# A change to a kernel

A Trainium2 kernel in raw Bass. Each change is traced through the code before it is run; then its result is given, and at the end why.

## The inputs

From the reference program:

~~~python
D_MODEL = 2048
BATCH = 1
SEQ = 256
DEPTH = 1
N_HEADS = 16
QK_NOPE_DIM = 128
QK_ROPE_DIM = 64
V_HEAD_DIM = 128
Q_LORA_RANK = 768
KV_LORA_RANK = 512
CONV_CHANNELS = D_MODEL
CONV_WIDTH = 31
CONV_PAD = CONV_WIDTH // 2
D_FF = 5632
ROPE_THETA = 10000.0
NORM_EPS = 1e-6
Q_BLOCK = 128
POS_OFFSET_MAX = 1024
COLS_CONV = 2 * CONV_CHANNELS
COLS_QDOWN = Q_LORA_RANK
COLS_KVDOWN = KV_LORA_RANK
COLS_KROPE = QK_ROPE_DIM
COLS_GATE_CONV = D_MODEL
COLS_GATE_MLA = D_MODEL
IN_COLS = COLS_CONV + COLS_QDOWN + COLS_KVDOWN + COLS_KROPE + COLS_GATE_CONV + COLS_GATE_MLA
IN_SPLITS = list(np.cumsum([COLS_CONV, COLS_QDOWN, COLS_KVDOWN, COLS_KROPE, COLS_GATE_CONV]).tolist())
kernel_name = "hybrid_conformer_mla_gated_encoder"
~~~

The reference program's inputs, by name, type and shape:

~~~text
x: float32 [1, 256, 2048]
positions: int32 [1, 256]
ffn1_norm_g: float32 [1, 2048]
ffn1_w_gate: float32 [1, 2048, 5632]
ffn1_w_up: float32 [1, 2048, 5632]
ffn1_w_down: float32 [1, 5632, 2048]
mix_norm_g: float32 [1, 2048]
w_in: float32 [1, 2048, 9536]
conv_w_dw: float32 [1, 31, 2048]
conv_b_dw: float32 [1, 2048]
conv_ln_g: float32 [1, 2048]
conv_ln_b: float32 [1, 2048]
conv_w_pw_out: float32 [1, 2048, 2048]
mla_q_norm_g: float32 [1, 768]
mla_w_uq: float32 [1, 768, 3072]
mla_kv_norm_g: float32 [1, 512]
mla_w_ukv: float32 [1, 512, 4096]
mla_w_o: float32 [1, 2048, 2048]
w_out: float32 [1, 2048, 2048]
ffn2_norm_g: float32 [1, 2048]
ffn2_w_gate: float32 [1, 2048, 5632]
ffn2_w_up: float32 [1, 2048, 5632]
ffn2_w_down: float32 [1, 5632, 2048]
final_norm_g: float32 [2048]
~~~

## The kernel

This version passes the check below. Parts that the changes do not touch are left out, as marked.

~~~python
from contextlib import ExitStack
import numpy as np
import concourse.bass as bass
from concourse import mybir
F32 = mybir.dt.float32
F32R = mybir.dt.float32r
I32 = mybir.dt.int32
ALU = mybir.AluOpType
ACT = mybir.ActivationFunctionType
AX = mybir.AxisListType
P = 128
T = 256
D = 2048
KT = D // P
D_FF = 5632
FT = D_FF // P
N_HEADS = 16
PAIRS = N_HEADS // 2
ROPE = 64
KV_RANK = 512
Q_RANK = 768
KVT = KV_RANK // P
QT = Q_RANK // P
TAPS = 31
PAD = TAPS // 2
HEAD_DIM = P + ROPE
SOFTMAX_SCALE = float(HEAD_DIM) ** -0.5
EPS = 1e-6
WIDE = 512
DEEP = 2
# ... lines 31 to 36 stand in the diff
class Group:
    def __init__(self, kind, stage, i, width, deep, u0):
        self.kind, self.stage, self.i, self.width, self.deep, self.u0 = kind, stage, i, width, deep, u0
        self.n = deep // DEEP
        self.last = u0 + self.n - 1
# ... lines 42 to 45 left out
        self.turns = 0
class Turn:
    def __init__(self, hi_before, lo_before, hi, lo):
        self.hi_before, self.lo_before, self.hi, self.lo = hi_before, lo_before, hi, lo
ON_ACT = ("gate", "glu_gate", "sig_conv", "sig_mla")
TURNS = {"up": (2, 1, 1), "resid": (2, 2, 2), "glu": (2, 1, 0), "kv": (2, 2, 2), "q1": (2, 2, 2),
# ... lines 52 to 54 left out
class Plan:
    def __init__(self):
        self.groups, self.turns, self.units = [], [], []
# ... lines 58 to 87 left out
        self.mean_turn = self.more_turns(1, 1, 0)
        self.var_turn = self.more_turns(1, 0, 1)
# ... lines 90 to 107 left out
    def add(self, kind, stage, i, width, deep):
# ... lines 109 to 114 left out
        if kind in TURNS:
            n, hi, lo = TURNS[kind]
# ... lines 117 to 131 left out
    def at(self, name):
        return self.stage(name)[0].u0
def encoder(nc, streams, xt_in, x_in, pos_in, gains_in, final_in, taps_in, const_in, freq_in, out):
    plan = Plan()
    groups, turns, units = plan.groups, plan.turns, plan.units
    n_units = len(units)
    H0 = plan.heads
    M0 = plan.at("mla_out")
    with ExitStack() as ctx:
        def sb(name, shape, dt=F32, stack=ctx):
            return stack.enter_context(nc.sbuf_tensor(name, shape, dt))
        def sem(name):
            return ctx.enter_context(nc.semaphore(name))
        raw = sb("raw", [P, SLOTS, UNIT])
        w_hi = sb("w_hi", [P, SLOTS, UNIT], F32R)
        w_lo = sb("w_lo", [P, SLOTS, UNIT], F32R)
# ... lines 148 to 167 left out
        outs = ExitStack()
        probs = sb("probs", [P, 2, 2 * T], F32, outs)
        probs_t = sb("probs_t", [P, 2, 2 * T], F32, outs)
        outs.close()
        outs = ExitStack()
        angle = sb("angle", [P, 2, 2, ROPE], F32, outs)
        laps = sb("laps", [P, 2, 2, ROPE], F32, outs)
        outs.close()
# ... lines 176 to 181 stand in the diff
        hidden = sb("hidden", [P, FT, 2, T], F32R, outs)
        final_gain = sb("final_gain", [P, D], F32, outs)
        outs.close()
        outs = ExitStack()
        x0_squares = sb("x0_squares", [P, 2, D], F32, outs)
        sb("before_xt", [P, FT * 2 * T - KT * T - 2 * D], F32, outs)
        xt = sb("xt", [P, KT, T], F32, outs)
        outs.close()
        padded = sb("padded", [P, KT, T + 2 * PAD])
        conv = padded[:, :, PAD:PAD + T]
        sb("before_attn", [P, 32])
        outs = ExitStack()
        attn = sb("attn", [P, KT, 2, T], F32R, outs)
        outs.close()
        outs = ExitStack()
        q_rope = sb("q_rope", [P, PAIRS, 4, T], F32, outs)
        outs.close()
        conv_acc = q_rope[:, 4:8, 1, :]
        conv_prod = (q_rope[:, 4:8, 2, :], q_rope[:, 4:8, 3, :])
        merged = sb("merged", [P, KT, 2, T], F32R)
        sig_conv = sb("sig_conv", [P, 2, D])
        outs = ExitStack()
        cq_raw = sb("cq_raw", [P, 2, Q_RANK], F32, outs)
        kr = sb("kr", [P, 2, ROPE], F32, outs)
        kr_cos = sb("kr_cos", [P, 2, ROPE], F32, outs)
        kr_sin = sb("kr_sin", [P, 2, ROPE], F32, outs)
        k_rot = sb("k_rot", [P, 2, 2, ROPE], F32, outs)
        outs.close()
# ... lines 210 to 216 stand in the diff
        ln_rstd = sb("ln_rstd", [P, T], F32, outs)
        outs.close()
        c_kv = sb("c_kv", [P, KVT, 2, T], F32R)
        c_q = sb("c_q", [P, QT, 2, T], F32R)
# ... lines 221 to 224 left out
        averager = sb("averager", [P, P])
        gain = {}
        at = 0
        for name, n in (("ffn1", KT), ("mix", KT), ("ffn2", KT), ("ln_g", KT), ("ln_b", KT), ("q", QT), ("kv", KVT)):
            gain[name] = gains[:, at:at + n, :]
            at += n
        bank = [ctx.enter_context(nc.psum_tensor(f"bank{n}", [P, WIDE], F32)) for n in range(6)]
# ... lines 232 to 238 stand in the diff
        xt_loaded = [sem(f"xt_loaded{j}") for j in range(KT // DEEP)]
        gains_loaded = sem("gains_loaded")
        x_loaded = sem("x_loaded")
        small_loaded = sem("small_loaded")
        final_loaded = sem("final_loaded")
        hi_ready = sem("hi_ready")
        lo_ready = sem("lo_ready")
        unit_used = sem("unit_used")
# ... lines 247 to 249 left out
        turn_hi = sem("turn_hi")
# ... lines 251 to 260 left out
        xt_hi = sem("xt_hi")
        xt_lo = sem("xt_lo")
# ... lines 263 to 268 left out
        tap_done = sem("tap_done")
# ... lines 270 to 281 left out
        head_hi = sem("head_hi")
        head_lo = sem("head_lo")
        channels_summed = sem("channels_summed")
        centered = sem("centered")
        ln_squared = sem("ln_squared")
# ... lines 287 to 297 left out
        def banks(g):
            return bank[2 * g.pair], bank[2 * g.pair + 1]
        def columns_of(g):
            return slice(WIDE * g.i, WIDE * (g.i + 1))
        def freed(g):
            return (by_act, g.act_before + 2) if g.kind in ON_ACT else (by_dve, g.dve_before + 2)
        def turn_freed(n):
            t = turns[n]
            return (turn_lo, t.lo_before + t.lo) if t.lo else (turn_hi, t.hi_before + t.hi)
# ... lines 307 to 310 left out
        NEXT_GAIN = {"ffn1_down": "mix", "w_out": "ffn2"}
        FACTOR = {"ffn1_down": 0.5, "w_out": 1.0, "ffn2_down": 0.5}
        KV_END, Q_END = plan.stage("latents")[0].last, plan.stage("latents")[2].last
        MIX_END = plan.stage("ffn1_down")[-1].last
        FFN2_END = plan.stage("w_out")[-1].last
        D1 = plan.at("ffn1_down")
        TAIL = n_units - SLOTS
# ... lines 318 to 326 stand in the diff
            n = int(0.85 * max(0, min(u, QR0) - CONV0)) + max(0, u - H0 - 4)
            open_groups = sum(u >= g.last + 7 for g in plan.stage("conv_in") if g.kind == "glu")
            return min(n, TAPS * open_groups, N_TAPS)
        def by_scalar(t):
# ... lines 331 to 338 left out
        def _(sp):
            def load(u):
                stage, at, n = units[u]
                if u >= SLOTS:
                    sp.wait_ge(lo_ready, u + 1 - SLOTS)
                sp.dma_start(raw[:, u % SLOTS, 0:n], streams[stage][at, :, 0:n]).then_inc(raw_loaded[u % SLOTS], 16)
# ... lines 345 to 358 stand in the diff
            sp.dma_start(pos_i[:, :], pos_in).then_inc(small_loaded, 16)
            for u in range(KT // DEEP, n_units):
                if u == plan.at("ffn2_up") + 8:
                    sp.wait_ge(unit_used, plan.at("ffn2_up"))
                    sp.dma_start(final_gain[:, :], final_in).then_inc(final_loaded, 16)
                load(u)
                if X0_AT - 4 <= u < X0_AT:
                    cols = slice(WIDE * (u - X0_AT + 4), WIDE * (u - X0_AT + 5))
                    sp.dma_start(x[:, :, cols], x_in[:, :, cols]).then_inc(x_loaded, 16)
            sp.wait_ge(out_by_dve, 1)
            sp.dma_start(out[:, 0, 0:HALF], x[:, 0, 0:HALF]).then_inc(stored, 16)
            sp.wait_ge(out_by_act, 1)
            sp.dma_start(out[:, 0, HALF:D], x[:, 0, HALF:D]).then_inc(stored, 16)
            for n in range(2):
                cols = slice(BY_DVE // 2 * n, BY_DVE // 2 * (n + 1))
                sp.wait_ge(out_by_dve, n + 2)
                sp.dma_start(out[:, 1, cols], x[:, 1, cols]).then_inc(stored, 16)
            sp.wait_ge(stored, 80)
        @block.scalar
        def _(act):
            def round_unit(u):
                n = units[u][2]
                j = u % SLOTS
                act.wait_ge(raw_loaded[j], 16 * (u // SLOTS + 1))
                if u >= SLOTS:
                    act.wait_ge(unit_used, u + 1 - SLOTS)
                act.activation(w_hi[:, j, 0:n], raw[:, j, 0:n], ACT.Copy).then_inc(hi_ready, 1)
# ... lines 386 to 391 stand in the diff
                    act.wait_ge(squared, squares[0] - kept)
                squares[0] += 1
                act.activation(dst, src, ACT.Square, accum_out=acc).then_inc(squared, 1)
            def finish(n):
                g = groups[n]
                cols = columns_of(g)
                if g.kind in ("gate", "glu_gate"):
                    func = ACT.Silu if g.kind == "gate" else ACT.Sigmoid
                    act.wait_ge(unit_used, g.last + 1)
# ... lines 401 to 404 left out
                    for tt in range(2):
                        act.activation(opened[:, tt, :], banks(g)[tt][:, :], func,
                                       scale=rstd[:, tt:tt + 1]).then_inc(by_act, 1)
                elif g.kind in ("sig_conv", "sig_mla"):
                    dst = sig_conv if g.kind == "sig_conv" else sig_mla
                    act.wait_ge(unit_used, g.last + 1)
# ... lines 411 to 413 left out
                    for tt in range(2):
                        act.activation(dst[:, tt, cols], banks(g)[tt][:, :], ACT.Sigmoid,
                                       scale=rstd[:, tt:tt + 1]).then_inc(by_act, 1)
# ... lines 417 to 429 left out
            def take_turns(n):
                g = groups[n]
                for b in range(g.turns):
# ... lines 433 to 436 left out
                    if g.kind in ("up", "merge"):
                        dst = hidden if g.kind == "up" else merged
                        act.activation(dst[:, k:k + 2, 0, :], pair, ACT.Copy).then_inc(turn_hi, 1)
                    elif g.kind in ("resid", "kv", "q1"):
                        dst, col = {"kv": (c_kv, "kv"), "q1": (c_q, "q"), "resid": (h, NEXT_GAIN.get(g.stage))}[g.kind]
                        for r in range(2):
                            act.activation(dst[:, k + r, 0, :], pair[:, r, :], ACT.Copy,
                                           scale=gain[col][:, k + r, :]).then_inc(turn_hi, 1)
                    elif g.kind == "glu":
                        act.activation(conv[:, k:k + 2, :], pair, ACT.Copy).then_inc(turn_hi, 1)
                    elif g.kind == "qrope":
                        act.activation(q_rope[:, k:k + 2, 0, :], pair, ACT.Copy).then_inc(turn_hi, 1)
            def take_late_turns():
                act.wait_ge(turned, plan.q_turn + 1)
                for r in range(2):
                    act.activation(c_q[:, 4 + r, 0, :], turned_bank[plan.q_turn % 2][:, r * T:(r + 1) * T], ACT.Copy,
                                   scale=gain["q"][:, 4 + r, :]).then_inc(turn_hi, 1)
# ... lines 454 to 456 left out
                for j in range(2):
                    rows = slice(ROPE * j, ROPE * (j + 1))
                    act.activation(k_rope[rows, j, :], t[rows, 0:T], ACT.Copy).then_inc(turn_hi, 1)
            def make_tap(n):
# ... lines 461 to 478 left out
                for r in range(4):
                    m = 4 * i + r
                    act.activation(conv_prod[made % 2][:, r, :], padded[:, m, t:t + T], ACT.Copy,
                                   scale=taps[:, m, t:t + 1]).then_inc(tap_made, 1)
# ... lines 483 to 489 left out
            def attend_scale(p):
                for j in range(2):
                    act.wait_ge(inv_ready, 2 * p + j + 1)
                    for q in range(2):
                        cols = slice(q * T, (q + 1) * T)
                        act.activation(probs[:, j, cols], probs[:, j, cols], ACT.Copy,
                                       scale=row_inv[:, j, q:q + 1]).then_inc(probs_ready, 1)
            def attend_turn(p):
                for j in range(2):
                    n = plan.probs_turn + 2 * p + j
                    act.wait_ge(turned, n + 1)
                    act.activation(probs_t[:, j, :], turned_bank[n % 2][:, :], ACT.Copy).then_inc(turn_hi, 1)
            def attend_out(p):
# ... lines 503 to 505 left out
                for j in range(2):
                    act.activation(attn[:, 2 * p + j, 0, :], out_bank[:, j * T:(j + 1) * T], ACT.Copy).then_inc(head_hi, 1)
            def keep_keys(s):
                act.wait_ge(unit_used, H0 + 4 * s + 3)
                if s:
                    act.wait_ge(scores_ready, 2 * s)
                act.activation(k_nope[:, :, :].rearrange("p j t -> p (j t)"), k_bank[:, :], ACT.Copy).then_inc(k_copied, 1)
            def keep_values(s):
                act.wait_ge(unit_used, H0 + 4 * s + 4)
                if s > 1:
                    act.wait_ge(value_summed, s - 1)
                act.activation(value[:, s % 2, :, :].rearrange("p k d -> p (k d)"), v_bank[:, :],
                               ACT.Copy).then_inc(v_copied, 1)
            def keep_mean():
                act.wait_ge(turned, plan.mean_turn + 1)
                act.activation(ln_mean[:, :], turned_bank[plan.mean_turn % 2][:, 0:T], ACT.Copy).then_inc(turn_hi, 1)
            def deviate(i):
                act.wait_ge(centered, i + 1)
                act.activation(ln_squares[:, 4 * i:4 * i + 4, :], conv[:, 4 * i:4 * i + 4, :],
                               ACT.Square).then_inc(ln_squared, 1)
            def ln_take_root():
                t = turns[plan.var_turn]
                act.wait_ge(turn_lo, t.lo_before + t.lo)
                act.activation(ln_root[:, :], ln_var[:, :], ACT.Sqrt).then_inc(ln_rooted, 1)
            def open_channels(n):
# ... lines 531 to 533 left out
                for r in range(2):
                    k = 2 * n + r
                    act.activation(active[:, k % 4, :], conv[:, k, :], ACT.Silu, scale=gain["ln_g"][:, k, :],
                                   bias=gain["ln_b"][:, k, :]).then_inc(ln_opened, 1)
            act.wait_ge(table_input, 1)
            act.activation(table[:, :], total[:, :], ACT.Copy).then_inc(table_loaded, 1)
            for u in range(n_units):
# ... lines 541 to 558 stand in the diff
                elif u - AHEAD + 1 in plan.ends and plan.ends[u - AHEAD + 1]:
                    finish(plan.ends[u - AHEAD + 1])
                if u - AHEAD in plan.turn_at:
                    take_turns(plan.turn_at[u - AHEAD])
                if u - AHEAD == Q_END + LATE_TURN_AFTER:
# ... lines 564 to 584 left out
                if part == 2 and 0 <= s < PAIRS:
                    keep_keys(s)
                if part == 3 and 0 <= s < PAIRS:
                    keep_values(s)
                if part == 3 and 1 <= s <= PAIRS:
# ... lines 590 to 598 stand in the diff
                    open_channels(u - LN_OPEN)
                if u == n_units - SLOTS:
                    act.wait_ge(table_loaded, 1)
                    act.wait_ge(small_loaded, 64)
                    act.activation(table[:, :], identity[:, 0:2], ACT.Sqrt).then_inc(table_loaded, 1)
            g = groups[-1]
            for tt in range(2):
                act.wait_ge(by_dve, g.dve_before + tt + 1)
                square(prod[:, tt, :], opened[:, tt, :], sums[:, STAT["final"], tt, g.i:g.i + 1])
# ... lines 608 to 611 left out
                cols = slice((HALF, BY_DVE)[tt], D)
                act.activation(x[:, tt, cols], x[:, tt, cols], ACT.Copy, scale=rstd[:, tt:tt + 1]).then_inc(out_by_act, 1)
# ... lines 614 to 616 left out
        def _(pe):
            def multiply(dst, fixed, moving, first, last):
                fixed_hi, fixed_lo = fixed
                moving_hi, moving_lo = moving
                pe.matmul(dst, fixed_hi, moving_hi, start=first, stop=False)
                pe.matmul(dst, fixed_hi, moving_lo, start=False, stop=False)
                return pe.matmul(dst, fixed_lo, moving_hi, start=False, stop=last)
            def turn(n, src, first_column):
                if n > 1:
                    pe.wait_ge(*turn_freed(n - 2))
                for r in range(2):
                    for tt in range(2):
                        c = first_column + r * P
                        last = pe.transpose(turned_bank[n % 2][:, r * T + tt * P:r * T + (tt + 1) * P],
                                            src[:, tt, c:c + P], identity[:, :])
                last.then_inc(turned, 1)
            def turn_group(n):
# ... lines 634 to 646 left out
                src = {"up": prod, "glu": prod, "kv": prod, "qrope": prod, "resid": x, "q1": cq_raw,
# ... lines 648 to 650 left out
            def late_turns():
# ... lines 652 to 656 left out
                for tt in range(2):
                    last = pe.transpose(turned_bank[n % 2][:, tt * P:(tt + 1) * P],
                                        k_rot[:, tt, :, :].rearrange("p d c -> p (d c)"), identity[:, :])
                last.then_inc(turned, 1)
# ... lines 661 to 667 left out
            def wait_banks(n):
# ... lines 669 to 672 left out
                elif n == plan.first_mla + 1:
                    pe.wait_ge(v_copied, PAIRS)
                    pe.wait_ge(head_hi, N_HEADS)
                    pe.wait_ge(head_lo, N_HEADS)
                elif n == plan.first_mla + 2:
                    pe.wait_ge(exp_ready, 2 * N_HEADS)
                elif n > 2:
                    pe.wait_ge(*freed(groups[n - 3]))
            def wait_stationary(g, k):
                if g.stage == "ffn1_up":
                    pe.wait_ge(xt_lo, k + 2)
                elif g.stage in ("ffn1_down", "ffn2_down"):
                    pe.wait_ge(turn_lo, low_turned(g.stage[:4] + "_up", ("up",), k))
                elif g.stage == "conv_in":
                    pe.wait_ge(turn_lo, low_turned("ffn1_down", ("resid",), k))
                elif g.stage == "q_rope":
                    t = turns[plan.q_turn]
                    pe.wait_ge(turn_lo, t.lo_before + t.lo)
                elif g.stage == "mla_out":
                    pe.wait_ge(head_lo, k + 2)
                elif g.stage == "conv_out":
                    pe.wait_ge(ln_lo, k // 2 + 1)
                elif g.stage == "w_out":
                    pe.wait_ge(turn_lo, low_turned("conv_out", ("merge",), k))
                elif g.stage == "ffn2_up":
                    pe.wait_ge(turn_lo, low_turned("w_out", ("resid",), k))
# ... lines 699 to 719 stand in the diff
                    tokens = slice(tt * P, (tt + 1) * P)
                    for u in range(TAIL, n_units):
                        if tt == 0:
                            pe.wait_ge(lo_ready, u + 1)
                        for r in range(DEEP):
                            k = DEEP * (u - g.u0) + r
                            cols = slice(r * WIDE, (r + 1) * WIDE)
                            last = multiply(banks(g)[tt][:, :], (hidden[:, k, 0, tokens], hidden[:, k, 1, tokens]),
                                            (w_hi[:, u % SLOTS, cols], w_lo[:, u % SLOTS, cols]), False, k == g.deep - 1)
                        if tt == 1:
                            last.then_inc(unit_used, 1)
                    if tt == 0:
                        last.then_inc(first_tile_done, 1)
            def attend_scores(p):
# ... lines 734 to 736 left out
                pe.wait_ge(turn_hi, turns[g.turn + p % 4 // 2].hi_before + 1)
# ... lines 738 to 741 left out
                for j in range(2):
                    for q in range(2):
                        cols = slice(q * P, (q + 1) * P)
                        dst = scores[j][:, q * T:(q + 1) * T]
                        pe.matmul(dst, q_nope[:, j, cols], k_nope[:, j, :], start=True, stop=False)
                        last = pe.matmul(dst, q_rope[:, p, 0, cols], k_rope[:, j, :], start=False, stop=True)
                    last.then_inc(scores_ready, 1)
            def attend_turn(p):
                for j in range(2):
# ... lines 751 to 753 left out
                    for q in range(2):
                        for k in range(2):
                            last = pe.transpose(turned_bank[n % 2][:, k * T + q * P:k * T + (q + 1) * P],
                                                probs[:, j, q * T + k * P:q * T + (k + 1) * P], identity[:, :])
                    last.then_inc(turned, 1)
            def attend_values(p):
                pe.wait_ge(v_copied, p + 1)
                if p:
                    pe.wait_ge(head_hi, 2 * p)
# ... lines 763 to 766 left out
                pe.wait_ge(turn_hi, t.hi_before + 1)
                for j in range(2):
                    for k in range(2):
                        last = pe.matmul(out_bank[:, j * T:(j + 1) * T], value[:, p % 2, k, j * P:(j + 1) * P],
                                         probs_t[:, j, k * T:(k + 1) * T], start=(k == 0), stop=(k == 1))
                last.then_inc(value_summed, 1)
            def block_of(u, k):
                cols = slice(k * P, (k + 1) * P)
                return w_hi[:, u % SLOTS, cols], w_lo[:, u % SLOTS, cols]
            def head_pair(s):
# ... lines 777 to 780 left out
                for j in range(2):
                    pe.wait_ge(lo_ready, u + j + 1)
                    for k in range(QT):
                        last = multiply(q_bank[:, j * T:(j + 1) * T], block_of(u + j, k),
                                        (c_q[:, k, 0, :], c_q[:, k, 1, :]), k == 0, k == QT - 1)
                    last.then_inc(unit_used, 1)
# ... lines 787 to 790 left out
                pe.wait_ge(lo_ready, u + 3)
                pe.wait_ge(k_copied, s) if s else pe.wait_ge(*freed(groups[plan.first_mla - 2]))
                for j in range(2):
                    for k in range(KVT):
                        last = multiply(k_bank[:, j * T:(j + 1) * T], block_of(u + 2, KVT * j + k),
                                        (c_kv[:, k, 0, :], c_kv[:, k, 1, :]), k == 0, k == KVT - 1)
                last.then_inc(unit_used, 1)
                pe.wait_ge(lo_ready, u + 4)
                pe.wait_ge(v_copied, s) if s else pe.wait_ge(*freed(groups[plan.first_mla - 1]))
                slot = (u + 3) % SLOTS
                for tt in range(2):
                    tokens = slice(tt * P, (tt + 1) * P)
                    for k in range(KVT):
                        cols = slice(2 * P * k, 2 * P * (k + 1))
                        last = multiply(v_bank[:, tt * T:(tt + 1) * T], (c_kv[:, k, 0, tokens], c_kv[:, k, 1, tokens]),
                                        (w_hi[:, slot, cols], w_lo[:, slot, cols]), k == 0, k == KVT - 1)
                last.then_inc(unit_used, 1)
                if s:
                    attend_turn(s - 1)
            def turn_after(u):
                if u in plan.turn_at:
                    turn_group(plan.turn_at[u])
            def average(t, summed):
# ... lines 814 to 820 stand in the diff
                if H0 <= u < M0:
                    head_pair((u - H0) // 4)
                    u += 4
                    continue
                if u == M0:
# ... lines 826 to 833 left out
                if u == M0:
                    attend_values(PAIRS - 2)
                if u == M0 + 3:
                    attend_turn(PAIRS - 1)
# ... lines 838 to 846 stand in the diff
        def _(dve):
            st = [0]
            def linked(ins):
                st[0] += 1
                ins.then_inc(stat_step, 1)
                dve.wait_ge(stat_step, st[0])
            def split_unit(u):
# ... lines 854 to 859 stand in the diff
                    dve.wait_ge(x0_squared, 2)
                else:
                    dve.wait_ge(squared, SQUARED[name])
                src = sums[:, stat, :, 0]
                if parts > 1:
                    linked(dve.tensor_reduce(total[:, :], sums[:, stat, :, 0:parts], AX.X, ALU.add))
                    src = total[:, :]
                dve.tensor_scalar(var[:, :], src, 1.0 / dim, EPS, ALU.mult, ALU.add).then_inc(var_ready, 1)
            def factor(name, dst):
# ... lines 869 to 871 left out
                linked(dve.reciprocal(dst[:, :], root[:, :]))
                linked(dve.tensor_tensor(root[:, :], dst[:, :], dst[:, :], ALU.mult))
                linked(dve.tensor_tensor(root[:, :], root[:, :], var[:, :], ALU.mult))
                linked(dve.tensor_scalar(root[:, :], root[:, :], -0.5, 1.5, ALU.mult, ALU.add))
                dve.tensor_tensor(dst[:, :], dst[:, :], root[:, :], ALU.mult).then_inc(factor_ready, 1)
# ... lines 877 to 882 left out
            def finish(n):
# ... lines 884 to 886 left out
                b, cols = banks(g), columns_of(g)
                dve.wait_ge(unit_used, g.last + 1)
                if g.kind in ("up", "glu"):
                    prod_free(g)
                    dve.wait_ge(by_act, groups[n - 1].act_before + 2)
                    for tt in range(2):
                        dve.scalar_tensor_tensor(out=prod[:, tt, :], in0=b[tt][:, :], scalar=rstd[:, tt:tt + 1],
                                                 in1=opened[:, tt, :], op0=ALU.mult, op1=ALU.mult).then_inc(by_dve, 1)
                elif g.kind in ("resid", "final"):
                    if g.stage == "ffn1_down" and g.i == 0:
                        dve.wait_ge(x_loaded, 64)
                    for tt in range(2):
                        dve.scalar_tensor_tensor(out=x[:, tt, cols], in0=b[tt][:, :], scalar=FACTOR[g.stage],
                                                 in1=x[:, tt, cols], op0=ALU.mult, op1=ALU.add).then_inc(by_dve, 1)
# ... lines 901 to 922 left out
                elif g.kind == "merge":
# ... lines 924 to 926 left out
                    for tt in range(2):
                        dve.wait_ge(by_dve, g.dve_before + tt + 1)
                        dve.tensor_tensor(sig_conv[:, tt, cols], sig_conv[:, tt, cols], sig_mla[:, tt, cols],
                                          ALU.add).then_inc(merge_ready, 1)
            def rotate_queries(g, b):
                def heads_of(ap):
                    return ap.rearrange("p (n c) -> p n c", c=ROPE)
                half = ROPE // 2
                prod_free(g)
                for tt in range(2):
                    src, cosines, sines = heads_of(b[tt][:, :]), heads_of(prod[:, tt, :]), heads_of(opened[:, tt, :])
# ... lines 938 to 948 left out
            def rotate_keys():
                half = ROPE // 2
# ... lines 951 to 960 left out
            def take_turns(n):
                g = groups[n]
                for b in range(g.turns):
# ... lines 964 to 968 left out
                    if g.kind in ("up", "merge"):
                        dst = hidden if g.kind == "up" else merged
# ... lines 971 to 973 left out
                    else:
                        dst, col = {"kv": (c_kv, "kv"), "q1": (c_q, "q"), "resid": (h, NEXT_GAIN.get(g.stage))}[g.kind]
# ... lines 976 to 980 left out
            def take_late_turns():
                dve.wait_ge(turn_hi, turns[plan.q_turn].hi_before + 2)
                for r in range(2):
                    dve.scalar_tensor_tensor(out=c_q[:, 4 + r, 1, :], in0=turned_bank[plan.q_turn % 2][:, r * T:(r + 1) * T],
                                             scalar=gain["q"][:, 4 + r, :], in1=c_q[:, 4 + r, 0, :], op0=ALU.mult,
                                             op1=ALU.subtract).then_inc(turn_lo, 1)
            def clear_once():
# ... lines 988 to 991 left out
                dve.memset(averager[:, :], 1.0 / D).then_inc(cleared, 1)
            def laps_of_angles():
# ... lines 994 to 1001 left out
                for n, shift in enumerate((0.0, 0.25)):
                    dve.tensor_scalar(laps[:, :, n, :], angle[:, :, n, :], 1.0 / (2.0 * np.pi), shift,
                                      ALU.mult, ALU.add).then_inc(angle_step, 1)
                dve.wait_ge(angle_step, 4)
                linked(dve.tensor_scalar(laps[:, :, :, :], laps[:, :, :, :], ROUNDER, ROUNDER, ALU.add, ALU.subtract))
            def reduced_angles():
                src = angle
                for c in TWO_PI_PARTS:
                    linked(dve.scalar_tensor_tensor(out=trig[:, :, :, :], in0=laps[:, :, :, :], scalar=-c,
                                                    in1=src[:, :, :, :], op0=ALU.mult, op1=ALU.add))
                    src = trig
# ... lines 1013 to 1015 left out
            def take_tap(n):
# ... lines 1017 to 1019 left out
                if by_scalar(t):
# ... lines 1021 to 1023 left out
                    dst = conv[:, 4 * i:4 * i + 4, :] if t == TAPS - 1 else conv_acc
                    dve.tensor_tensor(dst, conv_acc, conv_prod[made % 2], ALU.add).then_inc(tap_done, 1)
# ... lines 1026 to 1028 left out
                for r in range(4):
                    m = 4 * i + r
                    dve.scalar_tensor_tensor(out=conv_acc[:, r, :], in0=padded[:, m, t:t + T], scalar=taps[:, m, t:t + 1],
                                             in1=conv_acc[:, r, :], op0=ALU.mult, op1=ALU.add).then_inc(tap_done, 1)
            def attend_max(p):
                for j in range(2):
                    dve.wait_ge(scores_ready, 2 * p + j + 1)
                    dve.tensor_reduce(row_inv[:, j, :], scores[j][:, :].rearrange("p (q k) -> p q k", q=2), AX.X,
# ... lines 1037 to 1044 left out
            def keep_queries(s):
                dve.wait_ge(unit_used, H0 + 4 * s + 2)
                if s:
                    dve.wait_ge(scores_ready, 2 * s)
                dve.tensor_scalar(q_nope[:, :, :].rearrange("p j t -> p (j t)"), q_bank[:, :], 1.0, None,
                                  ALU.mult).then_inc(q_copied, 1)
            def split_heads(p):
                dve.wait_ge(head_hi, 2 * p + 2)
# ... lines 1053 to 1062 stand in the diff
            def ln_variance():
                dve.wait_ge(turned, plan.var_turn + 1)
                dve.tensor_scalar(ln_var[:, :], turned_bank[plan.var_turn % 2][:, 0:T], EPS, None,
                                  ALU.add).then_inc(turn_lo, 1)
            def ln_factor():
                dve.wait_ge(ln_rooted, 1)
                linked(dve.reciprocal(ln_rstd[:, :], ln_root[:, :]))
                linked(dve.tensor_tensor(ln_root[:, :], ln_rstd[:, :], ln_rstd[:, :], ALU.mult))
                linked(dve.scalar_tensor_tensor(out=ln_root[:, :], in0=ln_root[:, :], scalar=-0.5, in1=ln_var[:, :],
                                                op0=ALU.mult, op1=ALU.mult))
                linked(dve.scalar_tensor_tensor(out=ln_rstd[:, :], in0=ln_root[:, :], scalar=1.5, in1=ln_rstd[:, :],
                                                op0=ALU.add, op1=ALU.mult))
            def scale_channels(i):
                part = conv[:, 4 * i:4 * i + 4, :]
                dve.tensor_tensor(part, part, ln_rstd[:, None, :].to_broadcast((P, 4, T)), ALU.mult).then_inc(ln_scaled, 1)
            def split_channels(n):
                dve.wait_ge(ln_opened, 2 * n + 2)
                two = active[:, 2 * (n % 2):2 * (n % 2) + 2, :]
                dve.tensor_scalar(h[:, 2 * n:2 * n + 2, 0, :], two, 1.0, None, ALU.mult).then_inc(ln_hi, 1)
                dve.wait_ge(ln_hi, n + 1)
                dve.tensor_tensor(h[:, 2 * n:2 * n + 2, 1, :], two, h[:, 2 * n:2 * n + 2, 0, :],
                                  ALU.subtract).then_inc(ln_lo, 1)
            dve.memset(total[:, :], 0.0).then_inc(table_input, 1)
# ... lines 1086 to 1107 stand in the diff
                if u - AHEAD in plan.turn_at:
                    take_turns(plan.turn_at[u - AHEAD])
                if u - AHEAD == Q_END + LATE_TURN_AFTER:
                    take_late_turns()
# ... lines 1112 to 1121 left out
                for name, end, parts, dim, dst in (("mix", MIX_END, 4, D, rstd), ("kv", KV_END, 1, KV_RANK, rstd_kv),
# ... lines 1123 to 1125 left out
                    if u == end + AHEAD + 1:
                        factor(name, dst)
# ... lines 1128 to 1138 left out
                    take_tap(n)
                if part == 0 and 1 <= s <= PAIRS:
                    attend_inv(s - 1)
                if part == 1 and 0 <= s < PAIRS:
# ... lines 1143 to 1168 stand in the diff
                    if u == g.last + 8:
                        dve.wait_ge(final_loaded, 16)
                        dve.wait_ge(squared, SQUARED["ffn2"] + 2 * (g.i + 1))
                        for tt in range(2):
# ... lines 1173 to 1176 left out
            for tt in range(2):
                n = STAT["final"] + tt
                one = slice(tt, tt + 1)
                dve.wait_ge(*((first_tile_done, 1), (unit_used, n_units))[tt])
                part_of_x = x[:, tt, columns_of(g)]
                dve.scalar_tensor_tensor(out=prod[:, tt, :], in0=banks(g)[tt][:, :], scalar=FACTOR[g.stage], in1=part_of_x,
                                         op0=ALU.mult, op1=ALU.add).then_inc(by_dve, 1)
# ... lines 1184 to 1188 left out
                dve.tensor_scalar(var[:, one], total[:, one], 1.0 / D, EPS, ALU.mult, ALU.add).then_inc(var_ready, 1)
# ... lines 1190 to 1193 left out
                dve.scalar_tensor_tensor(out=rstd[:, one], in0=root[:, one], scalar=-3.0, in1=rstd[:, one],
                                         op0=ALU.add, op1=ALU.mult).then_inc(factor_ready, 1)
                dve.wait_ge(factor_ready, n)
                dve.wait_ge(gained, 7 + tt)
                for cols in ((slice(0, HALF),), (slice(0, BY_DVE // 2), slice(BY_DVE // 2, BY_DVE)))[tt]:
                    dve.tensor_scalar(x[:, tt, cols], x[:, tt, cols], rstd[:, one], None, ALU.mult).then_inc(out_by_dve, 1)
# ... lines 1200 to 1220 left out
def kernel(**inputs):
# ... lines 1222 to 1248 left out
    tokens = a["x"][0]
# ... lines 1250 to 1260 left out
    half = ROPE // 2
# ... lines 1262 to 1277 left out
~~~

## The check

Each version is built for the chip and then run in the instruction-level simulator with its race detector on. The run must end, and the outputs must be finite and agree with the reference within bounds. A version can fail by a data race, a semaphore race, a deadlock, NaN or inf, wrong values, a read of memory that it has not written, or a refusal by the build. The simulator fills memory that was never written with NaN and refuses most reads of bytes that still belong to an earlier tile.

## Change 1, to the kernel above

~~~diff
--- before.py
+++ after.py
@@ -31,6 +31,7 @@
 SLOTS = 4
 UNIT = WIDE * DEEP
 AHEAD = SLOTS
+HALVED = 3
 ROUNDER = 1.5 * 2.0 ** 23
 PI_BELOW = 3.1415925
 TWO_PI_PARTS = (6.25, 17.0 / 512.0, -1.7821788787841797e-05, 3.968374073792802e-09)
@@ -176,6 +177,7 @@
         prod = sb("prod", [P, 2, WIDE])
         opened = sb("opened", [P, 2, WIDE])
         conv_squares = opened[:, :, :].rearrange("p a b -> p (a b)")
+        row_sums = opened[:, :, :].rearrange("p a (b t) -> p (a b) t", b=2)
         active = prod[:, :, :].rearrange("p a (b t) -> p (a b) t", b=2)
         sb("before_hidden", [P, 256])
         outs = ExitStack()
@@ -210,7 +212,6 @@
         sig_mla = sb("sig_mla", [P, 2, D])
         outs = ExitStack()
         ln_squares = sb("ln_squares", [P, KT, T], F32, outs)
-        ln_sum = sb("ln_sum", [P, T], F32, outs)
         ln_mean = sb("ln_mean", [P, T], F32, outs)
         ln_var = sb("ln_var", [P, T], F32, outs)
         ln_root = sb("ln_root", [P, T], F32, outs)
@@ -232,7 +233,8 @@
         turned_bank = [ctx.enter_context(nc.psum_tensor(f"turned{n}", [P, WIDE], F32)) for n in range(2)]
         q_bank, k_bank, v_bank, out_bank = bank[0], bank[1], bank[2], bank[3]
         scores = bank[4:6]
-        first_loaded = sem("first_loaded")
+        first_loaded = [sem(f"first_loaded{u}") for u in range(HALVED)]
+        xt_first = sem("xt_first")
         first_hi = sem("first_hi")
         first_lo = sem("first_lo")
         raw_loaded = [sem(f"raw_loaded{j}") for j in range(SLOTS)]
@@ -318,9 +320,9 @@
         HALF = D // 2
         BY_DVE = 1216
         X0_AT, OPEN_AT = 12, 16
-        LN_SUMS, LN_CENTER, LN_DEVIATE, LN_SQUARES = M0 + 6, M0 + 10, M0 + 11, M0 + 13
-        LN_VAR, LN_SCALE, LN_OPEN = M0 + 16, M0 + 17, M0 + 18
-        MEAN_AT, VAR_AT = M0 + 5, M0 + 12
+        LN_SUMS, LN_CENTER, LN_DEVIATE, LN_SQUARES = H0 + 20, M0 + 9, M0 + 10, M0 + 12
+        LN_VAR, LN_FACTOR, LN_SCALE, LN_OPEN = M0 + 17, M0 + 18, M0 + 19, M0 + 20
+        MEAN_AT, VAR_AT = M0 + 4, M0 + 13
         CONV0, QR0 = plan.at("conv_in") + 22, plan.at("q_rope")
         N_TAPS = 4 * TAPS
         def taps_due(u):
@@ -345,14 +347,23 @@
             def load_xt(u):
                 k = slice(DEEP * u, DEEP * (u + 1))
                 sp.dma_start(xt[:, k, :], xt_in[:, k, :]).then_inc(xt_loaded[u], 16)
-            stage, at, n = units[0]
-            sp.dma_start(raw[:, 0, 0:WIDE], streams[stage][at, :, 0:WIDE]).then_inc(first_loaded, 16)
-            load_xt(0)
+            def load_half(u, r):
+                stage, at, n = units[u]
+                cols = slice(r * WIDE, (r + 1) * WIDE)
+                sp.dma_start(raw[:, u, cols], streams[stage][at, :, cols]).then_inc((first_loaded, raw_loaded)[r][u], 16)
+            load_half(0, 0)
+            sp.dma_start(xt[:, 0, :], xt_in[:, 0, :]).then_inc(xt_first, 16)
             sp.dma_start(gains[:, :, :], gains_in).then_inc(gains_loaded, 16)
-            sp.dma_start(raw[:, 0, WIDE:n], streams[stage][at, :, WIDE:n]).then_inc(raw_loaded[0], 16)
+            load_half(0, 1)
+            sp.dma_start(xt[:, 1, :], xt_in[:, 1, :]).then_inc(xt_loaded[0], 16)
             for u in range(1, KT // DEEP):
-                load_xt(u)
-                load(u)
+                if u < HALVED:
+                    load_half(u, 0)
+                    load_xt(u)
+                    load_half(u, 1)
+                else:
+                    load_xt(u)
+                    load(u)
             sp.dma_start(identity[:, :], const_in).then_inc(small_loaded, 16)
             sp.dma_start(taps[:, :, :], taps_in).then_inc(small_loaded, 16)
             sp.dma_start(freq[:, :, :], freq_in).then_inc(small_loaded, 16)
@@ -386,6 +397,22 @@
             def take_root(name):
                 act.wait_ge(var_ready, STAT[name])
                 act.activation(root[:, :], var[:, :], ACT.Sqrt).then_inc(root_ready, 1)
+            def raise_x(k):
+                act.activation(h[:, k, 0, :], xt[:, k, :], ACT.Copy, scale=gain["ffn1"][:, k, :]).then_inc(xt_hi, 1)
+            def open_unit(u):
+                act.wait_ge(first_loaded[u], 16)
+                act.activation(w_hi[:, u, 0:WIDE], raw[:, u, 0:WIDE], ACT.Copy).then_inc(first_hi, 1)
+                if u == 0:
+                    act.wait_ge(gains_loaded, 16)
+                    act.wait_ge(xt_first, 16)
+                    raise_x(0)
+                    act.wait_ge(xt_loaded[0], 16)
+                else:
+                    act.wait_ge(xt_loaded[u], 16)
+                    raise_x(DEEP * u)
+                raise_x(DEEP * u + 1)
+                act.wait_ge(raw_loaded[u], 16)
+                act.activation(w_hi[:, u, WIDE:UNIT], raw[:, u, WIDE:UNIT], ACT.Copy).then_inc(hi_ready, 1)
             squares = [0]
             def square(src, dst, acc, kept=1):
                 if squares[0] > kept:
@@ -541,18 +568,13 @@
                 s, part = (u - H0) // 4 - 1, (u - H0) % 4
                 if part == 0 and 1 <= s <= PAIRS:
                     attend_exp(s - 1)
-                if u == 0:
-                    act.wait_ge(first_loaded, 16)
-                    act.activation(w_hi[:, 0, 0:WIDE], raw[:, 0, 0:WIDE], ACT.Copy).then_inc(first_hi, 1)
-                    act.wait_ge(gains_loaded, 16)
-                if u < KT // DEEP:
-                    act.wait_ge(xt_loaded[u], 16)
-                    for k in range(DEEP * u, DEEP * (u + 1)):
-                        act.activation(h[:, k, 0, :], xt[:, k, :], ACT.Copy, scale=gain["ffn1"][:, k, :]).then_inc(xt_hi, 1)
-                if u == 0:
-                    act.wait_ge(raw_loaded[0], 16)
-                    act.activation(w_hi[:, 0, WIDE:UNIT], raw[:, 0, WIDE:UNIT], ACT.Copy).then_inc(hi_ready, 1)
+                if u < HALVED:
+                    open_unit(u)
                 else:
+                    if u < KT // DEEP:
+                        act.wait_ge(xt_loaded[u], 16)
+                        raise_x(DEEP * u)
+                        raise_x(DEEP * u + 1)
                     round_unit(u)
                 if u == OPEN_AT:
                     finish(0)
@@ -590,9 +612,8 @@
                     attend_turn(s - 1)
                 if u == MEAN_AT + AHEAD:
                     keep_mean()
-                if u in (LN_DEVIATE, LN_DEVIATE + 1):
-                    deviate(2 * (u - LN_DEVIATE))
-                    deviate(2 * (u - LN_DEVIATE) + 1)
+                if LN_DEVIATE <= u < LN_DEVIATE + 4:
+                    deviate(u - LN_DEVIATE)
                 if u == LN_VAR:
                     ln_take_root()
                 if LN_OPEN <= u < LN_OPEN + 8:
@@ -699,21 +720,33 @@
             def wide_unit(u, g):
                 fixed = STATIONARY[g.stage]
                 slot, w = u % SLOTS, g.width
-                if u:
+                if u >= HALVED:
                     pe.wait_ge(lo_ready, u + 1)
                     if g is plan.stage(g.stage)[0]:
                         wait_stationary(g, DEEP * (u - g.u0))
                 for r in range(DEEP):
                     k = DEEP * (u - g.u0) + r
-                    if u == 0:
-                        pe.wait_ge(first_lo if r == 0 else lo_ready, 1)
-                        pe.wait_ge(xt_lo, r + 1)
-                    moving = w_hi[:, slot, r * w:(r + 1) * w], w_lo[:, slot, r * w:(r + 1) * w]
+                    hi, lo = w_hi[:, slot, r * w:(r + 1) * w], w_lo[:, slot, r * w:(r + 1) * w]
+                    if u < HALVED:
+                        last = open_tile(u, r, k, banks(g), hi, lo)
+                        continue
                     for tt in range(2):
                         tokens = slice(tt * P, (tt + 1) * P)
-                        last = multiply(banks(g)[tt][:, 0:w], (fixed[:, k, 0, tokens], fixed[:, k, 1, tokens]), moving,
+                        last = multiply(banks(g)[tt][:, 0:w], (fixed[:, k, 0, tokens], fixed[:, k, 1, tokens]), (hi, lo),
                                         k == 0, k == g.deep - 1)
                 last.then_inc(unit_used, 1)
+            def open_tile(u, r, k, dst, hi, lo):
+                a, b = slice(0, P), slice(P, T)
+                pe.wait_ge(*((first_hi, u + 1), (hi_ready, u + 1))[r])
+                pe.wait_ge(xt_hi, k + 1)
+                pe.matmul(dst[0][:, :], h[:, k, 0, a], hi, start=k == 0, stop=False)
+                pe.matmul(dst[1][:, :], h[:, k, 0, b], hi, start=k == 0, stop=False)
+                pe.wait_ge(*((first_lo, u + 1), (lo_ready, u + 1))[r])
+                pe.matmul(dst[0][:, :], h[:, k, 0, a], lo, start=False, stop=False)
+                pe.matmul(dst[1][:, :], h[:, k, 0, b], lo, start=False, stop=False)
+                pe.wait_ge(xt_lo, k + 1)
+                pe.matmul(dst[0][:, :], h[:, k, 1, a], hi, start=False, stop=False)
+                return pe.matmul(dst[1][:, :], h[:, k, 1, b], hi, start=False, stop=False)
             def last_units():
                 g = groups[-1]
                 for tt in range(2):
@@ -814,7 +847,7 @@
                 pe.wait_ge(cleared, 5)
                 pe.wait_ge(channels_summed, summed)
                 pe.wait_ge(*turn_freed(t - 2))
-                pe.matmul(turned_bank[t % 2][:, 0:T], averager[:, :], ln_sum[:, :], start=True,
+                pe.matmul(turned_bank[t % 2][:, 0:T], averager[:, :], row_sums[:, 0, :], start=True,
                           stop=True).then_inc(turned, 1)
             u = 0
             while u < TAIL:
@@ -838,9 +871,9 @@
                 if u == M0 + 4:
                     attend_values(PAIRS - 1)
                 if u == MEAN_AT:
-                    average(plan.mean_turn, 2)
+                    average(plan.mean_turn, 5)
                 if u == VAR_AT:
-                    average(plan.var_turn, 4)
+                    average(plan.var_turn, 10)
                 u += 1
             last_units()
         @block.vector
@@ -854,6 +887,18 @@
                 n, j = units[u][2], u % SLOTS
                 dve.wait_ge(hi_ready, u + 1)
                 dve.tensor_tensor(w_lo[:, j, 0:n], raw[:, j, 0:n], w_hi[:, j, 0:n], ALU.subtract).then_inc(lo_ready, 1)
+            def lower_x(k):
+                dve.wait_ge(xt_hi, k + 1)
+                dve.scalar_tensor_tensor(out=h[:, k, 1, :], in0=xt[:, k, :], scalar=gain["ffn1"][:, k, :],
+                                         in1=h[:, k, 0, :], op0=ALU.mult, op1=ALU.subtract).then_inc(xt_lo, 1)
+            def open_unit(u):
+                dve.wait_ge(first_hi, u + 1)
+                dve.tensor_tensor(w_lo[:, u, 0:WIDE], raw[:, u, 0:WIDE], w_hi[:, u, 0:WIDE], ALU.subtract).then_inc(first_lo, 1)
+                lower_x(DEEP * u)
+                dve.wait_ge(hi_ready, u + 1)
+                dve.tensor_tensor(w_lo[:, u, WIDE:UNIT], raw[:, u, WIDE:UNIT], w_hi[:, u, WIDE:UNIT],
+                                  ALU.subtract).then_inc(lo_ready, 1)
+                lower_x(DEEP * u + 1)
             def variance(name, parts, dim):
                 stat = STAT[name]
                 if name == "x0":
@@ -1053,10 +1098,20 @@
                 for j in range(2):
                     dve.tensor_tensor(attn[:, 2 * p + j, 1, :], out_bank[:, j * T:(j + 1) * T], attn[:, 2 * p + j, 0, :],
                                       ALU.subtract).then_inc(head_lo, 1)
-            def sum_channels(src, half):
-                tokens = slice(half * P, (half + 1) * P)
-                dve.tensor_reduce(ln_sum[:, tokens], src[:, :, tokens].rearrange("p k t -> p t k"), AX.X,
-                                  ALU.add).then_inc(channels_summed, 1)
+            adds = [0]
+            def add_channels(a, b, dst):
+                if adds[0]:
+                    dve.wait_ge(channels_summed, adds[0])
+                adds[0] += 1
+                dve.tensor_tensor(dst, a, b, ALU.add).then_inc(channels_summed, 1)
+            def sum_channels(src, i):
+                if i == 0:
+                    add_channels(src[:, 0:4, :], src[:, 4:8, :], row_sums)
+                elif i < 3:
+                    add_channels(row_sums, src[:, 4 * i + 4:4 * i + 8, :], row_sums)
+                else:
+                    add_channels(row_sums[:, 0:2, :], row_sums[:, 2:4, :], row_sums[:, 0:2, :])
+                    add_channels(row_sums[:, 0, :], row_sums[:, 1, :], row_sums[:, 0, :])
             def center(i):
                 part = conv[:, 4 * i:4 * i + 4, :]
                 dve.tensor_tensor(part, part, ln_mean[:, None, :].to_broadcast((P, 4, T)), ALU.subtract).then_inc(centered, 1)
@@ -1086,22 +1141,14 @@
             dve.wait_ge(gains_loaded, 16)
             for u in range(n_units):
                 s, part = (u - H0) // 4 - 1, (u - H0) % 4
-                if u < KT // DEEP:
-                    for k in range(DEEP * u, DEEP * (u + 1)):
-                        dve.wait_ge(xt_hi, k + 1)
-                        dve.scalar_tensor_tensor(out=h[:, k, 1, :], in0=xt[:, k, :], scalar=gain["ffn1"][:, k, :],
-                                                 in1=h[:, k, 0, :], op0=ALU.mult, op1=ALU.subtract).then_inc(xt_lo, 1)
-                        if k == 0:
-                            dve.wait_ge(first_hi, 1)
-                            dve.tensor_tensor(w_lo[:, 0, 0:WIDE], raw[:, 0, 0:WIDE], w_hi[:, 0, 0:WIDE],
-                                              ALU.subtract).then_inc(first_lo, 1)
+                if u < HALVED:
+                    open_unit(u)
+                elif u < KT // DEEP:
+                    lower_x(DEEP * u)
+                    lower_x(DEEP * u + 1)
                 if part == 0 and 1 <= s <= PAIRS:
                     attend_max(s - 1)
-                if u == 0:
-                    dve.wait_ge(hi_ready, 1)
-                    dve.tensor_tensor(w_lo[:, 0, WIDE:UNIT], raw[:, 0, WIDE:UNIT], w_hi[:, 0, WIDE:UNIT],
-                                      ALU.subtract).then_inc(lo_ready, 1)
-                else:
+                if u >= HALVED:
                     split_unit(u)
                 if u - AHEAD + 1 in plan.ends:
                     finish(plan.ends[u - AHEAD + 1])
@@ -1143,26 +1190,24 @@
                     keep_queries(s)
                 if (s == PAIRS + 1 and part == 0) or (2 <= s <= PAIRS and part == 1):
                     split_heads(s - 2)
-                if u in (LN_SUMS, LN_SUMS + 1):
+                if LN_SUMS <= u < LN_SUMS + 4:
                     if u == LN_SUMS:
                         dve.wait_ge(tap_done, CONV_DONE)
-                        dve.wait_ge(unit_used, M0)
                     sum_channels(conv, u - LN_SUMS)
-                if u in (LN_CENTER, LN_CENTER + 1):
-                    dve.wait_ge(turn_hi, turns[plan.mean_turn].hi_before + 1)
-                    center(2 * (u - LN_CENTER))
-                    center(2 * (u - LN_CENTER) + 1)
-                if u in (LN_SQUARES, LN_SQUARES + 1):
-                    dve.wait_ge(ln_squared, 4)
+                if LN_CENTER <= u < LN_CENTER + 4:
+                    if u == LN_CENTER:
+                        dve.wait_ge(turn_hi, turns[plan.mean_turn].hi_before + 1)
+                    center(u - LN_CENTER)
+                if LN_SQUARES <= u < LN_SQUARES + 4:
+                    dve.wait_ge(ln_squared, min(u - LN_SQUARES + 2, 4))
                     sum_channels(ln_squares, u - LN_SQUARES)
                 if u == LN_VAR:
                     ln_variance()
-                if u in (LN_SCALE, LN_SCALE + 1):
-                    if u == LN_SCALE:
-                        ln_factor()
-                        dve.wait_ge(centered, 4)
-                    scale_channels(2 * (u - LN_SCALE))
-                    scale_channels(2 * (u - LN_SCALE) + 1)
+                if u == LN_FACTOR:
+                    ln_factor()
+                    dve.wait_ge(centered, 4)
+                if LN_SCALE <= u < LN_SCALE + 4:
+                    scale_channels(u - LN_SCALE)
                 if LN_OPEN <= u < LN_OPEN + 8:
                     split_channels(u - LN_OPEN)
                 for g in plan.stage("ffn2_down")[:3]:
~~~

### Trace

1. Hunks in order.
   - `HALVED = 3`: new constant.
   - `row_sums`: a view of `opened` as [P, 4, 256].
   - `ln_sum` is removed, so the later `ln_*` tensors slide down 1 KiB.
   - `first_loaded` becomes three semaphores and `xt_first` is new.
   - LN schedule constants move, and `LN_FACTOR` is new.
   - SP loads units 0 to 2 in halves.
   - ACT gains `raise_x` and `open_unit`, and `deviate` runs one per trip.
   - PE gains `open_tile`, and `average` reads `row_sums[:, 0, :]` with counts 5 and 10.
   - DVE gains `lower_x`, `open_unit` and chained adds in place of `tensor_reduce`. The LN steps spread out, and `dve.wait_ge(unit_used, M0)` goes.

2. Opening loads. For u=0, `load_half(0, 0)` gives `first_loaded[0]` 16, then come `xt_first`, gains, `raw_loaded[0]` 16 and `xt_loaded[0]` 16. Units 1 and 2 each give `first_loaded[u]` 16, `xt_loaded[u]` 16 and `raw_loaded[u]` 16. Unit 3 uses `load(3)`.
   Does a shared semaphore mix two DMAs? `raw_loaded[0]` next rises through `load(4)`, which waits `lo_ready` 1. That comes from DVE after `hi_ready` 1, which ACT issues after `raw_loaded[0]` reached 16. `round_unit(4)` then waits 32. The order is closed. Each half has its own semaphore, which satisfies the Trainium skill's DMA page: only the full 16 means landed data.

3. Overwrite of raw slot 0 by `load(4)`. The readers are ACT and DVE on both halves. DVE's second-half subtract raises `lo_ready` and is queued after the first-half one. It waits `hi_ready` 1, ACT's last reading instruction of that unit. Units 1 and 2 work the same way with `lo_ready` 2 and 3.

4. ACT and DVE opening. ACT u=0: wait first half, `first_hi` 1, gains, `xt_first`, `raise_x(0)`, `xt_loaded[0]`, `raise_x(1)`, raw, `hi_ready` 1. ACT never waits on DVE here. DVE u=0: `first_hi` 1, subtract (`first_lo` 1), `lower_x(0)` on `xt_hi` 1, `hi_ready` 1, `lo_ready` 1, `lower_x(1)` on `xt_hi` 2. At u=2: `first_hi` 3, `xt_hi` 5, `hi_ready` 3, `xt_hi` 6. At u=3: `raise_x(6)`, `raise_x(7)`, then `round_unit(3)` on `raw_loaded[3]` 16. All counts follow on, and no cycle appears.

5. PE opening. In `open_tile` with u=1, r=1, k=3: waits `hi_ready` 2, `xt_hi` 4, `lo_ready` 2, `xt_lo` 4. Each operand is awaited before its matmul. `start=k == 0` falls on one matmul per bank, the first to each. Interleaving two banks does not share a zero region, since the skill's PSUM page gives `first_mm` one whole bank and no other. The products are hi·hi, hi·lo, lo·hi as in `multiply`. `k == g.deep - 1` is 15, never reached with k at most 5, so `stop=False` matches. At u=3, `wait_stationary` asks `xt_lo` 8, reached when DVE finishes u=3.

6. `row_sums` geometry. `opened` is 2 × 512 floats, so the view is four rows of 256. For `conv`, i=0 adds channels 0:4 and 4:8; i=1 adds 8:12; i=2 adds 12:16; i=3 folds 4 to 2, then 2 to 1. That is five adds, each waiting `channels_summed` on the previous one, and 10 after both passes. `average(..., 5)` and `average(..., 10)` agree. All operands are F32 SBUF; shapes are [P,4,T], [P,2,T] and [P,T].

7. Is `opened` free from H0+20 to M0+15? Printed users are the gate finishes, `rotate_queries` and the final square. The `up` and `glu` finishes, beside the gates, read it too. `rotate_queries` belongs to `q_rope`, ahead of the heads; gates return with `ffn2_up`. The printed merge tail works on `sig_conv` in place. Lines 901 to 922 are left out, so no claim rests on them. The second pass overwrites row 0 after the mean matmul read it: DVE passed `turn_hi` at LN_CENTER, which ACT raised after `turned`.

8. Does `dve.wait_ge(tap_done, CONV_DONE)` at H0+20 precede the taps' own issue on DVE? `taps_due` gives int(0.85·(QR0−CONV0)) + 16 at that u. With `conv_in` of eight groups (64 units), three latents groups (24) and the two sigmoid gates (64) ahead of `q_rope`, QR0−CONV0 = 130, giving 110 + 16 = 126, at least 124. `take_tap` stands earlier in the same trip. The plan itself is left out, so that unit order is inferred. One printed fact supports it: `conv_acc` occupies `q_rope` pairs 4 to 7, and `attn` shares that address, so taps must end before pair 4's output, around the same units.

9. The dropped `unit_used` M0 wait. It guarded `ln_sum`, which shared bytes with `c_kv`/`c_q` (8 + 12 KiB). `row_sums` lies elsewhere. The remaining `ln_*` are 16 + 4 KiB, inside the same 20 KiB. The first writer is `keep_mean`, waiting `turned` from the matmul at M0+4, after every head matmul; the TensorE page states that matmuls complete in program order. `deviate` follows through `centered`.

10. Mean path. PE at M0+4 waits `turn_freed(mean_turn - 2)`, a probs turn ACT copies at M0+7. ACT's `round_unit(M0+7)` needs `unit_used` M0+4, satisfied by units through M0+3. `attend_values(PAIRS - 1)` just before already needs those copies. `keep_mean` sits at M0+8, after the probs copy, so the `turn_hi` order stands. DVE centers at M0+9 to M0+12.

11. Variance path. ACT deviates i at M0+10+i against `centered` i+1 from M0+9+i. DVE sums at M0+12 to M0+15 with `ln_squared` 2, 3, 4, 4: i=0 reads deviations 0 and 1, i=1 reads 2, i=2 reads 3. PE at M0+13 waits count 10, from DVE trip M0+15, whose unit needs `unit_used` M0+12; PE has passed that. `ln_variance` comes at M0+17, the root in the same ACT trip, the factor at M0+18.

12. Scaling runs M0+19 to M0+22 and opening M0+20 to M0+27. Opening n needs part n//2, scaled by M0+19+n//2. The exact `ln_scaled` wait is left out; the increments keep count and order. `conv_out` only begins after `mla_out`'s 32 units, so `ln_lo` arrives in time, and `active` in `prod` finishes before that.

13. Weighing. No printed line yields a certain fault. The riskiest access is the early `row_sums` write into `opened`, closed by `rotate_queries` preceding the heads and by the `channels_summed` chain. The remaining doubt is the tap count at H0+20, which would deadlock if short; the arithmetic leaves two taps spare. The forecast is a pass.

Verdict before the run: it passes the check (chance of passing: 85 in 100).

### Result

The version failed with a data race.

~~~text
RaceCondition: Single-core race (core 0)
WRITE(opened) without proper synchronization with prior op READ(probs_t) which is PE instruction #5673, but this WRITE is only synchronized with PE instructions through #5672.
Prior Instruction I-11676 :  PE Matmult wait:S[turn_hi]>=68 out=[dt.float32@bank3_set:[[512, 128], [1, 256]]] in=[dt.float32@probs_t_set:[[1024, 128], [1, 256]], dt.float32@value_set:[[1024, 128], [1, 128]]] start_tensor_calc=True stop_tensor_calc=False tile_size=(128, 128) tile_position=(0, 0) 
Current Instruction I-18946 : DVE TensorTensor wait:S[tap_done]>=240 out=[dt.float32@opened_set:[[1024, 128], [1, 1024]]] in=[dt.float32@padded_set+15:[[4576, 128], [286, 4], [1, 256]], dt.float32@padded_set+1159:[[4576, 128], [286, 4], [1, 256]]] op=AluOpType.add  update:S[channels_summed]++1
~~~

## Trying a fix

The message pairs DVE's write of `opened`, waiting `tap_done` 240, with PE read #5673 of `probs_t`, waiting `turn_hi` 68; DVE is synchronized only through #5672. Step 7 missed the overlay: `probs` and `probs_t`, 4 KiB each, are closed, then `prod` and `opened`, 4 KiB each, take the same addresses. `row_sums` lies in `opened`, and `LN_SUMS = H0 + 20` starts its adds while the heads still use `probs_t`. Their last read is `attend_values(PAIRS - 1)` at M0+4. A wait alone at H0+20 would deadlock, and delaying only the sums past M0+7 would leave too little room before `MEAN_AT`. The repair needs a wait for `value_summed` at `PAIRS`, with the sums and the dependent LN schedule later. This keeps the buffer and chained adds; `prod` has the same conflict, and no other printed place is known free.

~~~diff
--- before.py
+++ after.py
@@ -321,7 +321,7 @@
         BY_DVE = 1216
         X0_AT, OPEN_AT = 12, 16
-        LN_SUMS, LN_CENTER, LN_DEVIATE, LN_SQUARES = H0 + 20, M0 + 9, M0 + 10, M0 + 12
-        LN_VAR, LN_FACTOR, LN_SCALE, LN_OPEN = M0 + 17, M0 + 18, M0 + 19, M0 + 20
-        MEAN_AT, VAR_AT = M0 + 4, M0 + 13
+        LN_SUMS, LN_CENTER, LN_DEVIATE, LN_SQUARES = M0 + 6, M0 + 12, M0 + 13, M0 + 15
+        LN_VAR, LN_FACTOR, LN_SCALE, LN_OPEN = M0 + 20, M0 + 21, M0 + 22, M0 + 23
+        MEAN_AT, VAR_AT = M0 + 7, M0 + 16
         CONV0, QR0 = plan.at("conv_in") + 22, plan.at("q_rope")
         N_TAPS = 4 * TAPS
@@ -1194,4 +1194,5 @@
                     if u == LN_SUMS:
                         dve.wait_ge(tap_done, CONV_DONE)
+                        dve.wait_ge(value_summed, PAIRS)
                     sum_channels(conv, u - LN_SUMS)
                 if LN_CENTER <= u < LN_CENTER + 4:
~~~

Eight `value_summed` increments cover every `probs_t` read. The wait at M0+6 follows `split_heads(6)` at M0+5 and needs ACT's turn copy at M0+7, whose unit can proceed. The mean at M0+7 needs sums through M0+9; the variance at M0+16 needs sums through M0+18. Opening ends at M0+30, before `conv_out` at M0+32. No space or count grows. The main risk is a left-out use of `opened` or `prod` in an `mla_out` finish, or a hidden wait; a pass is more likely. Chance of passing: 80 in 100.

The patched version passed the check.

The pass confirms that the wait for `value_summed` and the moved schedule order the shared bytes; the patched version was not run on a chip. The patch cures the fault but gives up the overlap with the heads: the first pass moves from H0+20 to M0+6 and the later LN steps by three trips. The wait and each shift were not tested alone. The forecast's use of ACT's turn copy at M0+7 rests partly on left-out lines.

## Why change 1 failed

Tensors laid on the same bytes need an order between engines: a write to one must wait for the last earlier access to those bytes through the other. Before the change the sums went to `ln_sum`, away from these bytes, so no wait was needed here. The values on a chip could go wrong too: the add can destroy probabilities still to be read, and ACT's later `attend_turn` copies can overwrite the sums (not run).

The trace in hindsight. Step 7 went wrong. It asked whether `opened` is free from H0+20, then searched only for uses under that name: "Printed users are the gate finishes, `rotate_queries` and the final square." It assumed one name per address.

Step 8 used this same kind of overlap for `attn` and `q_rope`, so the mechanism was already on the page. Step 9 stopped at "`row_sums` lies elsewhere" without asking what else lies there. Step 13 then closed the riskiest access with `rotate_queries` and the `channels_summed` chain, neither of which orders PE's reads or ACT's writes of `probs_t`. Its doubt about the tap count did not decide the run: the message shows that the first add was reached after its `tap_done` wait.

To carry over. When a change gives a buffer a new use or moves a write earlier in a kernel that closes allocation stacks, list every tensor laid on the same bytes and find the wait that puts its last reader and writer outside the new lifetime.
